# A change to a kernel

A Trainium2 kernel in raw Bass. Each change is traced through the code before it is run; then its result is given, and at the end why.

## The inputs

From the reference program:

~~~python
D_MODEL = 1024
BATCH = 1
SEQ = 256
DEPTH = 2
DEC_BATCH = 8
DEC_SEQ = 1
PAST_LEN = 2048
PAGE_SIZE = 128
N_EVEN = (DEPTH + 1) // 2
N_ODD = DEPTH // 2
MIX_WIDTH = D_MODEL
GLA_HEADS = 4
GLA_VALUE = MIX_WIDTH // 2
GLA_DV = GLA_VALUE // GLA_HEADS
GLA_DK = GLA_DV // 2
GLA_LOWRANK = 16
GATE_NORMALIZER = 16.0
GLA_CHUNK = 64
CONV_CH = MIX_WIDTH - GLA_VALUE
CONV_K = 3
IN0_WIDTHS = (GLA_HEADS * GLA_DK, GLA_HEADS * GLA_DK, GLA_VALUE, GLA_VALUE, GLA_LOWRANK,
              CONV_CH, CONV_CH, CONV_CH)
IN0_DIM = sum(IN0_WIDTHS)
S5_WIDTH = D_MODEL
S5_GROUP = 16
S5_GROUPS = S5_WIDTH // S5_GROUP
S5_STATE = 64
D_FF = 11 * 256
N_EXPERTS = 8
TOP_K = 2
D_FF_EXPERT = 7 * D_MODEL // 2
EPS = 1e-6
kernel_name = "hybrid_gla_shortconv_s5_moe_decode_step"
~~~

The reference program's inputs, by name, type and shape:

~~~text
x_prompt: float32 [1, 256, 1024]
x_sample: float32 [8, 1, 1024]
c_prompt: float32 [1, 1024]
c_sample: float32 [8, 1024]
state_gla: float32 [8, 1, 4, 64, 128]
state_conv: float32 [8, 1, 2, 512]
state_s5_re: float32 [8, 1, 64, 64]
state_s5_im: float32 [8, 1, 64, 64]
w_ada: float32 [2, 1024, 6144]
b_ada: float32 [2, 6144]
g_norm: float32 [2, 4, 1024]
w_in0: float32 [1, 1024, 3088]
w_gate_up: float32 [1, 16, 256]
b_gate_up: float32 [1, 256]
g_head_norm: float32 [1, 128]
w_conv: float32 [1, 3, 512]
w_out0: float32 [1, 1024, 1024]
w_ffn_gate: float32 [1, 1024, 2816]
w_ffn_up: float32 [1, 1024, 2816]
w_ffn_down: float32 [1, 2816, 1024]
w_in1: float32 [1, 1024, 1024]
s5_a_re: float32 [1, 64, 64]
s5_a_im: float32 [1, 64, 64]
s5_log_dt: float32 [1, 64]
s5_b_re: float32 [1, 64, 64, 16]
s5_b_im: float32 [1, 64, 64, 16]
s5_c_re: float32 [1, 64, 16, 64]
s5_c_im: float32 [1, 64, 16, 64]
s5_d: float32 [1, 64, 16]
w_glu: float32 [1, 1024, 2048]
w_router: float32 [1, 1024, 8]
w_exp_gate: float32 [1, 8, 1024, 3584]
w_exp_up: float32 [1, 8, 1024, 3584]
w_exp_down: float32 [1, 8, 3584, 1024]
~~~

## The kernel

This version passes the check below. Parts that the changes do not touch are left out, as marked.

~~~python
from contextlib import ExitStack
import numpy as np
import concourse.bass as bass
from concourse import mybir
ALU = mybir.AluOpType
ACT = mybir.ActivationFunctionType
AX = mybir.AxisListType
F32 = mybir.dt.float32
F32R = mybir.dt.float32r
I32 = mybir.dt.int32
P = 128
D = 1024
KT = D // P
# ... lines 14 to 26 left out
W = 512
NCHK = FFE // W
# ... lines 29 to 31 left out
PIECE = KT * W
RING = 3
HALF = PIECE // 2
# ... lines 35 to 39 left out
OVER = 5
JOBS = EXPERTS + OVER
HALF_JOBS = 5
FULL_JOBS = EXPERTS - 1 - HALF_JOBS
BIG = FULL_JOBS
LOT = 64
BIG_OVER = 32
BIG_SPLIT = BIG - 1
FULL_ROW = LOT
LOT_ROW = FULL_ROW + P * BIG
FIRST_ROW = LOT_ROW + LOT * HALF_JOBS
OVER_ROW = FIRST_ROW + LOT
BIG_ROW = OVER_ROW + P * OVER
ROW_COUNT = BIG_ROW + LOT
# ... lines 54 to 66 left out
SEQ += [("glu", _t) for _t in range(2 * KT)] + [("ada", 22), ("ada", 23)]
TILE_AT = {name: n for n, name in enumerate(SEQ)}
TILES = {name: TILE_AT[(name, 0)] for name in ("out0", "ffn", "down", "in1", "glu")}
TILES["ada1b"] = TILE_AT[("ada", 16)]
GROUPS = [range(i, min(i + 4, FT)) for i in range(0, FT, 4)]
EARLY = (0, 1, 2, 12, 13, 14, 15, 18, 38, 39, 40, 41, 42, 43, 44)
OUT_ORDER = (0, 2, 4, 1, 3, 5)
OUT0_KS = (0, 1, 4, 5, 6, 7, 2, 3)
# ... lines 75 to 80 stand in the diff
DENSE_PIECES = []
for _n, _c in enumerate(IN0_COLS):
    DENSE_PIECES.append((len(PIECES), "in0", 4 * _n))
    PIECES += [(("w_in0", 0, _c), KT, W), _ada_piece(4 + _n)]
for _i in range(2):
    DENSE_PIECES.append((len(PIECES), "out0", 4 * _i))
    PIECES.append((("w_out0", 0, W * _i), KT, W))
_t = 0
for _i in range(0, FF, W):
    for _w in ("w_ffn_gate", "w_ffn_up"):
        DENSE_PIECES.append((len(PIECES), "ffn", _t))
        PIECES.append(((_w, 0, _i), KT, min(W, FF - _i)))
        if _t == 0:
            PIECES += [_ada_piece(i) for i in (10, 11, 12)]
        _t += min(W, FF - _i) // P
PIECES.append(_ada_piece(13))
DOWN_PIECES = []
for _i in range(8):
    if _i == 6:
        DENSE_PIECES.append((len(PIECES), "in1", 0))
        PIECES.append((("w_in1", 0, 0), KT, W))
# ... lines 102 to 104 left out
PIECES.append((("w_in1", 0, W), KT, W))
PIECES += [_ada_piece(i) for i in range(14, 22)]
for _i in range(2):
    for _j in range(2):
        DENSE_PIECES.append((len(PIECES), "glu", 8 * _i + 4 * _j))
        PIECES.append((("w_glu", 0, D * _j + W * _i), KT, W))
# ... lines 111 to 129 left out
for _n in range(HALF_JOBS * NCHK):
# ... lines 131 to 135 left out
    if _c == NCHK - 1:
        if _k + 1 < HALF_JOBS:
# ... lines 138 to 142 left out
def counts_of(names, jobs_before, first):
    counts = {}
    for items, before in ((FIRST_LOT, 0), (MIX, BIG)):
        at = jobs_before(before) + first
# ... lines 147 to 161 left out
def hybrid_trunk(nc, x_prompt, x_sample, c_prompt, c_sample, state_gla, state_conv, state_s5_re, state_s5_im,
                 b_ada, g_norm, w_glr, w_gate_up, b_gate_up, g_head_norm, w_conv, s5_a_re, s5_a_im, s5_log_dt, s5_b_re,
                 s5_b_im, s5_c_re, s5_c_im, s5_d, w_router, dense_rows, expert_rows,
                 y_prompt, y_sample, gla_prompt, conv_last, s5_re_prompt, s5_im_prompt,
                 gla_sample, conv_old, s5_re_sample, s5_im_sample):
    with ExitStack() as ctx:
        ctx.enter_context(nc.allow_non_contiguous_dma(reason="small vectors and states"))
        def sb(name, shape, dt=F32):
            return ctx.enter_context(nc.sbuf_tensor(name, shape, dt))
        def sem(name):
            return ctx.enter_context(nc.semaphore(name))
        ring = [sb(f"ring{i}", [P, PIECE]) for i in range(RING)]
        with ExitStack() as plain:
            plain_hi, plain_lo = ([plain.enter_context(nc.sbuf_tensor(f"plain_{n}{i}", [P, HALF], F32)) for i in range(3)]
                                  for n in ("hi", "lo"))
            plain_parts = plain.enter_context(nc.sbuf_tensor("plain_parts", [P, 2 * KT * T], F32))
        w_hi = [sb(f"w_hi{i}", [P, HALF], F32R) for i in range(3)]
        w_lo = [sb(f"w_lo{i}", [P, HALF], F32R) for i in range(3)]
# ... lines 180 to 194 left out
        modrow = sb("modrow", [P, W])
# ... lines 196 to 210 left out
        bank = [ctx.enter_context(nc.psum_tensor(f"bank{i}", [P, W], F32)) for i in range(8)]
# ... lines 212 to 220 left out
        def view(at, *shape, rows=P):
            assert at + int(np.prod(shape)) <= ARENA
            return shaped(arena[0:rows, at:at + int(np.prod(shape))], shape)
# ... lines 224 to 235 left out
        v_tok = view(V * T, 2, W)
# ... lines 237 to 239 left out
        attn = view(6600, 2, W)
# ... lines 241 to 267 left out
        b_raw = view(9968, 2, W)
# ... lines 269 to 281 left out
        c_steps = [shaped(w[2][:, :], (S5T, 4, 16)) for w in (plain_hi, plain_lo)]
        turn_cos = shaped(fT_flat[:, 0:2048], (KT, 4, CHUNKS))
        turn_sin = shaped(sq_flat[:, 0:2048], (KT, 4, CHUNKS))
        pads, mats = plain_hi[0:2], plain_lo[0:2]
        turns, turn_tmp = (shaped(w[1][:, :], (S5T, CHUNKS)) for w in (plain_hi, plain_lo))
# ... lines 287 to 292 left out
        work = [shaped(plain_parts[:, 1024 * i:1024 * i + 1024], (4, 4, CHUNKS)) for i in range(2)]
        x_in = [shaped(plain_parts[:, 2048 + 584 * i:2632 + 584 * i], (2, 4, CHUNKS + NS + 1)) for i in range(2)]
        decay = [shaped(plain_parts[:, 3216 + 256 * i:3472 + 256 * i], (4, CHUNKS)) for i in range(2)]
# ... lines 296 to 301 left out
        g_act = view(4096, 2, W)
        h_act = view(5120, 2, W)
        h_t = [two(2048 + 2 * W * i, W) for i in range(2)]
        y_job = view(7168, 2, W)
# ... lines 306 to 308 left out
        before = view(9352, P)
# ... lines 310 to 353 left out
        x_raw_b = view(3072, D, rows=LOT)
        xg_raw = shaped(fT_flat[:, 0:512], (KT, LOT))
        xg_b = shaped(fT_flat[:, 512:1024], (KT, LOT))
        x_lots = [arena[LOT * (k % 2):LOT * (k % 2) + LOT, D * (k // 2):D * (k // 2) + D] for k in range(HALF_JOBS)]
# ... lines 358 to 362 left out
        y_lot = view(3072, W)
# ... lines 364 to 369 left out
        x_rows = nc.dram_tensor("x_rows", (ROW_COUNT, D), F32).ap()
        turn_rows = nc.dram_tensor("turn_rows", (2 * P, S5T * CHUNKS), F32).ap()
        y_rows = nc.dram_tensor("y_rows", (ROW_COUNT, D), F32).ap()
        ring_loaded = [sem(f"ring_loaded{i}") for i in range(RING)]
        half_loaded = [sem(f"half_loaded{i}") for i in range(HALVES)]
        c_loaded, vec_loaded, x_loaded, small_loaded, s0_router_loaded = (
            sem(n) for n in ("c_loaded", "vec_loaded", "x_loaded", "small_loaded", "s0_router_loaded"))
        consts_ready, v_step, p_step, a_step, t_step = (
            sem(n) for n in ("consts_ready", "v_step", "p_step", "a_step", "t_step"))
        start_t, start_copied, cs_ready, cs_cleared = (
            sem(n) for n in ("start_t", "start_copied", "cs_ready", "cs_cleared"))
        acc_full, acc_free, row_t, mod_ready = (sem(n) for n in ("acc_full", "acc_free", "row_t", "mod_ready"))
        sq_ready, ms_ready, root_ready, scaled_ready, h_ready, x_ready, pre_ready = (
            sem(n) for n in ("sq_ready", "ms_ready", "root_ready", "scaled_ready", "h_ready", "x_ready", "pre_ready"))
        z_full, z_copied, gate_parts, b_ready, exps_ready, kd_ready, qk_ready = (
            sem(n) for n in ("z_full", "z_copied", "gate_parts", "b_ready", "exps_ready", "kd_ready", "qk_ready"))
        tok_full, tok_copied, att_full, att_masked, ds_full, s_ready = (
            sem(n) for n in ("tok_full", "tok_copied", "att_full", "att_masked", "ds_full", "s_ready"))
        spread_ready, kv_full, kv_added, mixed_o, mixed_y, conv_u = (
            sem(n) for n in ("spread_ready", "kv_full", "kv_added", "mixed_o", "mixed_y", "conv_u"))
        osq_ready, oms_ready, oroot_ready, q_split, o_sample_full = (
            sem(n) for n in ("osq_ready", "oms_ready", "oroot_ready", "q_split", "o_sample_full"))
        s5_loaded, c_raw_loaded, s5_rows_ready, exp_ready, trig_ready, s5_cols_t, s5_cols = (
            sem(n) for n in ("s5_loaded", "c_raw_loaded", "s5_rows_ready", "exp_ready", "trig_ready", "s5_cols_t",
                             "s5_cols"))
        steps_ready, c_now_ready, turns_ready, table_ready, table_saved, turns_loaded, u_cleared, k_cleared, u_first, u_second = (
            sem(n) for n in ("steps_ready", "c_now_ready", "turns_ready", "table_ready", "table_saved",
                             "turns_loaded", "u_cleared", "k_cleared",
                             "u_first", "u_second"))
        b_pad_ready, c_pad_ready, tr_full, b_mat_ready, lag_full, lag_copied, k_full, k_pad_ready, k_mat_ready = (
            sem(n) for n in ("b_pad_ready", "c_pad_ready", "tr_full", "b_mat_ready", "lag_full", "lag_copied", "k_full", "k_pad_ready",
                             "k_mat_ready"))
        w_full, w_used, w_ready, decay_ready, z_ready, xre_ready, xim_ready, xs_ready, y_full, y_used, y_moved = (
            sem(n) for n in ("w_full", "w_used", "w_ready", "decay_ready", "z_ready", "xre_ready", "xim_ready", "xs_ready", "y_full",
                             "y_used", "y_moved"))
        last_copied, s5_t, s5_out, glu_ready, s5_stored = (
            sem(n) for n in ("last_copied", "s5_t", "s5_out", "glu_ready", "s5_stored"))
        logits_full, logits_copied, lg_full, xt_full, xt_copied, moe_consts, lg_ready, sel_ready, pos_full, jobs_ready = (
            sem(n) for n in ("logits_full", "logits_copied", "lg_full", "xt_full", "xt_copied", "moe_consts",
# ... lines 409 to 416 stand in the diff
                             "ht_full", "ht_hi_ready", "ht_lo_ready", "down_done"))
        y_ready, pick_ready, x_zeroed, x_scattered, x_raw_loaded, y_row_stored, y_lots_stored = (
            sem(n) for n in ("y_ready", "pick_ready", "x_zeroed", "x_scattered", "x_raw_loaded",
                             "y_row_stored", "y_lots_stored"))
        y_gathered = [sem(f"y_gathered{b}") for b in range(3)]
        y_weighted, y_mixed, y_ms_ready, y_root_ready, out_ready = (
            sem(n) for n in ("y_weighted", "y_mixed", "y_ms_ready", "y_root_ready", "out_ready"))
        outs_t, outs_copied_act, outs_copied_dve, y_stored = (
            sem(n) for n in ("outs_t", "outs_copied_act", "outs_copied_dve", "y_stored"))
        hid_ready, out_done, down_first = sem("hid_ready"), sem("out_done"), sem("down_first")
        pieces, at = [], 0
# ... lines 428 to 430 left out
        dense_halves = [(i, q, TILE_AT[(name, t + 2 * q + 1)] + 1) for i, name, t in DENSE_PIECES
                        for q in range(pieces[i][2] // 256)]
        DENSE_HALVES = len(dense_halves)
        used, ada_piece = [None] * len(pieces), {}
        for i, ((name, layer, c0, *_), _, _) in enumerate(PIECES):
            if name == "w_ada":
                ada_piece[12 * layer + c0 // W] = i
                used[i] = (acc_full, TILE_AT[("ada", 12 * layer + c0 // W)] + 1)
        for i in range(8):
            used[DOWN_PIECES[i]] = (acc_full, TILES["down"] + i + 1) if i % 2 else (down_first, i // 2 + 1)
        for n, (i, _, _) in enumerate(dense_halves):
            used[i] = (raw_used, n + 1)
        assert None not in used
        PARTS_OF = {"in0": 0, "out0": KT, "ffn": KT + 5, "in1": 2 * KT + 5, "glu": 3 * KT + 5}
        h_parts = two(0, KT, T)
        def slot(i):
            _, k, n = pieces[i]
            return ring[i % RING][:, 0:k * n].rearrange("p (k n) -> p k n", n=n)
        NPIECES = len(pieces)
# ... lines 450 to 459 left out
        def dense_half(n):
            i, q, _ = dense_halves[n]
            return slot(i)[:, :, 256 * q:256 * q + 256], [x[dense_slot(n)][:, :].rearrange("p (k n) -> p k n", n=256)
                                                         for x in (w_hi, w_lo)]
        def split_dense_hi(act, n):
            i, _, _ = dense_halves[n]
            act.wait_ge(ring_loaded[i % RING], 16 * (i // RING + 1))
            if dense_prior(n) is not None:
                act.wait_ge(acc_full, dense_halves[dense_prior(n)][2])
            raw, (hi, _) = dense_half(n)
            act.activation(hi, raw, ACT.Copy).then_inc(hi_ready, 1)
        def split_dense_lo(dve, n):
            dve.wait_ge(hi_ready, n + 1)
            raw, (hi, lo) = dense_half(n)
            dve.tensor_tensor(lo, raw, hi.bitcast(F32), ALU.subtract).then_inc(raw_used, 1)
        kinds = KINDS
        released = {"gate": gate_full, "up": up_full, "down": down_done}
# ... lines 477 to 484 stand in the diff
        NU = 2 * NH
        def unit_count(j, u):
            return NU * j + DENSE_HALVES + u + 1
        def unit_free(eng, s, u):
            kind, c = kinds[u // 4]
            if u % 4 < 3:
                eng.wait_ge(early_units_used, 3 * (EXPERT_PIECES * s + u // 4) + u % 4 + 1)
            else:
                eng.wait_ge(released[kind], NCHK * s + c + 1)
# ... lines 494 to 503 stand in the diff
            dve.tensor_tensor(lo_slots[u % AHEAD], raw_unit(u), hi_slots[u % AHEAD].bitcast(F32),
                              ALU.subtract).then_inc(done, 1)
        def big_unit(item, q):
            return 4 * BIG_PIECES.index((item[0], item[2])) + q
        def mix_count(item, q):
            return DENSE_HALVES + UNIT_AT[item] + q + 1
        def lot_bank(c):
            return bank[2 if c % 2 == 0 else 6]
        def big_slot_free(eng, n):
            if n < AHEAD:
                unit_free(eng, BIG_SPLIT - 1, NU + n - AHEAD)
                return
            p, q = divmod(n - AHEAD, 4)
            if q < 3:
                eng.wait_ge(early_units_used, 3 * (EXPERT_PIECES * BIG_SPLIT + p) + q + 1)
            else:
                name, c = BIG_PIECES[p]
                eng.wait_ge({"big_gate": gate_full, "big_up": up_full, "big_down": down_done}[name], NCHK * BIG_SPLIT + c + 1)
        def for_jobs(eng, job, mix, first_units):
# ... lines 523 to 525 left out
            eng.wait_ge(jobs_ready, 2)
            more = eng.value_load(tabi[0:1, 0:1], min_val=0, max_val=OVER)
            mix(MIX)
            with eng.If(more > 0):
                with eng.Fori(0, more) as k:
# ... lines 531 to 534 left out
        def turned(i):
            half = slice(W * (i % 2), W * (i % 2) + W)
# ... lines 537 to 541 left out
                return x_res[0:NS, 2, half], NS
            return g_rows[2][0:NS, half], NS
        block = ctx.enter_context(nc.Block())
        @block.sync
        def _(sp):
            sp.dma_start(crow[0:1, :], c_prompt).then_inc(c_loaded, 16)
            sp.dma_start(crow[1:NC, :], c_sample).then_inc(c_loaded, 16)
            for i, (src, k, n) in enumerate(pieces):
# ... lines 550 to 563 stand in the diff
                        .then_inc(y_lots_stored, 16)
            def load_x(j):
                sp.wait_ge(x_scattered, 16 * 6)
                if j > 1:
                    sp.wait_ge(gath_full, 2 * (j - 1))
                at = FULL_ROW + P * (j - 1)
                sp.dma_start(x_raw, x_rows[at:at + P, :]).then_inc(x_raw_loaded, 16)
            def rest(j, e):
                for h in range(HALVES, NH):
                    load(j, h, e)
            def first_halves(j, e):
                for h in range(HALVES):
# ... lines 576 to 592 stand in the diff
                e = expert_of(j)
                for h in range(NH):
                    load(j, h, e)
                    if h == HALVES + 3:
                        sp.wait_ge(y_ready, 2 * j)
                        if j == 1:
                            store_lot(FIRST_ROW, y_b)
                        else:
                            at = FULL_ROW + P * (j - 2)
                            sp.dma_start(y_rows[at:at + P, :], y_job.rearrange("q a b -> q (a b)")).then_inc(y_row_stored, 16)
                    if h == HALVES + 24:
                        load_x(j + 1)
            big_expert = expert_of(BIG)
            lot_experts = [expert_of(BIG + 1 + k) for k in range(HALF_JOBS)]
            stream = [item for item in MIX if item[0] in WEIGHTS]
            y_due = {min(UNIT_AT[item] // 2 + 1 + HALVES + 3, NH * EXPERTS - 1): item for item in LAST_DOWN[1:-1]}
            for m in range(NH * BIG, NH * EXPERTS):
                item = stream[(m - NH * BIG) // 2]
                name, k, c = item
# ... lines 612 to 619 stand in the diff
                    sp.dma_start(y_rows[at:at + P, :], y_job.rearrange("q a b -> q (a b)")).then_inc(y_row_stored, 16)
                if m in y_due:
                    item = y_due[m]
                    sp.wait_ge(y_ready, Y_COUNT[item])
                    if item[0] == "big_down":
                        at = FULL_ROW + P * (BIG - 1)
                        sp.dma_start(y_rows[at:at + P, :], y_job.rearrange("q a b -> q (a b)")).then_inc(y_row_stored, 16)
                        store_lot(BIG_ROW, y_b)
                    else:
                        store_lot(LOT_ROW + LOT * (item[1] - 1), y_lot)
            with sp.If(more > 0):
                with sp.Fori(0, more) as k:
                    e = expert_of(k + EXPERTS)
                    at = sp.snap(k * P + OVER_ROW)
                    first_halves(k + EXPERTS, e)
                    sp.wait_ge(gath_full, 2 * k + 2 * BIG)
                    sp.dma_start(x_raw, x_rows[bass.ds(at, P), :]).then_inc(x_raw_loaded, 16)
                    rest(k + EXPERTS, e)
                    sp.wait_ge(y_ready, 2 * k + 2 * EXPERTS + 2)
                    sp.dma_start(y_rows[bass.ds(at, P), :], y_job.rearrange("q a b -> q (a b)")).then_inc(y_row_stored, 16)
            sp.wait_ge(y_row_stored, 16 * more + 16 * BIG)
            sp.wait_ge(y_ready, Y_COUNT[LAST_DOWN[-1]])
            store_lot(LOT_ROW + LOT * (LAST_DOWN[-1][1] - 1), y_lot)
            for b in range(3):
                sp.wait_ge(out_ready, b + 1)
                if b < 2:
                    sp.dma_start(y_prompt[0, P * b:P * b + P, :], x_res[:, b, :]).then_inc(y_stored, 16)
                else:
                    sp.dma_start(y_sample[:, 0, :], x_res[0:NS, b, :]).then_inc(y_stored, 16)
            sp.wait_ge(y_stored, 48)
        @block.gpsimd
        def _(pool):
# ... lines 652 to 689 left out
            pool.wait_ge(acc_full, TILE_AT[("ada", 3)] + 1)
# ... lines 691 to 739 left out
            pool.wait_ge(acc_full, TILES["down"] + KT)
# ... lines 741 to 747 left out
            pool.wait_ge(acc_full, TILES["in1"] + KT)
# ... lines 749 to 773 left out
            pool.dma_start(x_rows.rearrange("(j p) d -> p j d", p=P),
                           zero_rows.unsqueeze(1).broadcast_to([P, ROW_COUNT // P, D])).then_inc(x_zeroed, 16)
            pool.dma_start(y_rows[OVER_ROW:BIG_ROW, :].rearrange("(j p) d -> p j d", p=P),
# ... lines 777 to 779 left out
            for i, (a, b) in enumerate(((s5_re_prompt, s5_re_sample), (s5_im_prompt, s5_im_sample))):
                pool.dma_start(a[0, 0].rearrange("(t g) p -> t (g p)", g=2), out_rows[:, i, :]).then_inc(s5_stored, 16)
                pool.dma_start(b, s_out_rows[:, 2 * i:2 * i + 2, :]).then_inc(s5_stored, 16)
            pool.wait_ge(s5_stored, 64)
            pool.wait_ge(glu_ready, KT)
# ... lines 785 to 810 left out
            def table_of_jobs():
# ... lines 812 to 821 left out
                pool.tensor_scalar(room, rank, FULL_JOBS + 0.5, -float(LOT), ALU.is_ge, ALU.mult)
# ... lines 823 to 825 left out
                pool.tensor_scalar(jump_big, is_big, float(BIG_ROW - FULL_ROW - P * BIG), None, ALU.mult)
# ... lines 827 to 831 left out
                step(pool.tensor_scalar(tmp8, tmp8, float(P - LOT), None, ALU.mult))
# ... lines 833 to 837 left out
                step(pool.tensor_scalar(tmp8, tmp8, -float(LOT), None, ALU.mult))
                step(pool.tensor_tensor(room, room, tmp8, ALU.add))
                step(pool.tensor_scalar(tmp8, is_big, float(LOT), float(P), ALU.mult, ALU.add))
# ... lines 841 to 896 left out
            for b in range(3):
                rows = P if b < 2 else NS
                for i in range(2):
                    pool.indirect_dma_start(x_rows, bass.IndirectOffsetOnAxis(row_i[0:rows, i, b:b + 1], 0),
# ... lines 901 to 904 left out
            pool.wait_ge(y_lots_stored, 32 * (HALF_JOBS + 2))
            for b in range(3):
                rows = P if b < 2 else NS
                for i, to in enumerate((y_first[0:rows, b, :], y_second[b][0:rows, :])):
                    pool.indirect_dma_start(to, None, y_rows, bass.IndirectOffsetOnAxis(row_i[0:rows, i, b:b + 1], 0))\
# ... lines 910 to 913 left out
        def _(act):
# ... lines 915 to 930 left out
            def evac(out, func=ACT.Copy, rows=P, n=T, **more):
                act.wait_ge(acc_full, tile[0] + 1)
                act.activation(out, tile_bank(tile[0])[0:rows, 0:n], func, **more).then_inc(acc_free, 1)
                tile[0] += 1
                for m, (_, _, full) in enumerate(dense_halves):
                    if full == tile[0] and m + 3 < DENSE_HALVES and m + 3 not in EARLY:
                        split_dense_hi(act, m + 3)
            def ada(i):
                if i:
                    act.wait_ge(row_t, i)
                evac(modrow[:, :], n=W)
            def square(k, src):
                act.activation(sq[:, k, :], src, ACT.Square).then_inc(sq_ready, 1)
            def evac_f(k):
                act.wait_ge(acc_full, tile[0] + 1)
# ... lines 946 to 992 left out
            def in0(*ts):
                for t in ts:
# ... lines 995 to 997 left out
                    elif OG <= role < CH_H:
# ... lines 999 to 1029 left out
            def head(h):
                act.wait_ge(acc_full, TILE_AT[("gla", h)] + 1)
# ... lines 1032 to 1126 left out
            for t in range(KT):
# ... lines 1128 to 1132 left out
                if t == 5:
                    act.wait_ge(acc_full, dense_halves[40][2])
# ... lines 1135 to 1173 left out
            act.wait_ge(acc_full, TILES["in1"] + KT)
# ... lines 1175 to 1213 left out
            act.activation(hT[QUAD:2 * QUAD, :, TP:T], y_one[0:QUAD, :, 1, :], ACT.Copy).then_inc(y_moved, 1)
            ada(21)
            act.wait_ge(c_pad_ready, KT)
            act.wait_ge(y_moved, 2)
# ... lines 1218 to 1229 left out
            for group in (range(0, 4), range(4, 8)):
                for t in group:
                    evac(fT[:, t, :])
                for t in (*group, None):
                    if t is not None:
                        evac(zg_sig[:, t % 4, :], ACT.Sigmoid)
                    if t != group[0]:
                        last = group[-1] if t is None else t - 1
                        act.wait_ge(glu_ready, last + 1)
# ... lines 1239 to 1247 left out
            for n in range(6):
# ... lines 1249 to 1252 left out
                act.activation(x_tok[0:rows, n // 2, W * (n % 2):W * (n % 2) + W], bank[n % 4][0:rows, :], ACT.Copy)\
# ... lines 1254 to 1260 left out
            act.wait_ge(lots_turned, 1)
            act.activation(xg_raw.rearrange("q a b -> q (a b)"), bank[7][:, :], ACT.Copy).then_inc(xg_lots_ready, 1)
            def job(j, s, after):
# ... lines 1264 to 1266 left out
                for u in range(NU):
                    kind, c = kinds[u // 4]
                    unit_free(act, s, u)
                    if u + AHEAD < NU:
                        split_hi(act, j, s, u + AHEAD)
                    elif after == "full":
                        split_hi(act, j + 1, s + 1, u + AHEAD - NU)
# ... lines 1274 to 1282 left out
                    if h == NH - 4:
                        ht_hi(NCHK - 1)
                    if h in (NH - 4, NH - 3) and after != "alone":
                        xg_hi(s + 1, h - (NH - 4))
                    if after == "mix" and h == NH - 3:
                        act.wait_ge(lots_turned, 2)
                        act.wait_ge(y_lots_stored, 32)
                        act.activation(xg_b.rearrange("q a b -> q (a b)"), bank[1][:, :], ACT.Copy).then_inc(xg_lots_ready, 1)
                        act.wait_ge(lots_turned, 3)
                        act.activation(xg_raw.rearrange("q a b -> q (a b)"), bank[3][:, :], ACT.Copy).then_inc(xg_lots_ready, 1)
                    if h == NH - 1:
                        if after == "alone" or s:
                            act.wait_ge(y_row_stored, 16 * s)
                        act.activation(y_job[:, 0, :], bank[4][:, :], ACT.Copy).then_inc(y_ready, 1)
            def mix(items):
                for item in items:
                    name, k, c = item
                    if name in ("big_gate", "big_up", "big_down"):
# ... lines 1301 to 1307 stand in the diff
                        act.wait_ge(raw_used, mix_count(item, 3))
                        act.activation(g_act_lot[:, c % 2, :], lot_bank(c)[:, 0:256], ACT.Silu).then_inc(g_ready, 1)
                    if name == "big_gate":
                        act.wait_ge(gate_full, NCHK * BIG_SPLIT + c + 1)
                        act.activation(g_act[:, c % 2, :], bank[0][:, :], ACT.Silu)
                        act.activation(g_act_b[:, c % 2, :], bank[1][:, 0:256], ACT.Silu).then_inc(g_ready, 1)
                    if name == "big_turn":
                        act.wait_ge(ht_full, TURN_AT[item])
# ... lines 1316 to 1320 left out
                    if name == "x":
                        act.wait_ge(lots_turned, k + 2)
                        act.activation(xg_raw.rearrange("q a b -> q (a b)"), bank[6][:, :], ACT.Copy).then_inc(xg_lots_ready, 1)
                    if item in Y_COUNT:
# ... lines 1325 to 1331 left out
                        else:
                            act.wait_ge(raw_used, mix_count(item, 3))
# ... lines 1334 to 1370 left out
        def _(dve):
# ... lines 1372 to 1648 left out
            dve.wait_ge(acc_full, TILES["ffn"] + 2 * FT)
# ... lines 1650 to 1787 left out
            ins.then_inc(y_moved, 1)
# ... lines 1789 to 1793 left out
            for t in range(KT):
# ... lines 1795 to 1797 left out
                dve.tensor_tensor(fT[:, t, :], fT[:, t, :], zg_sig[:, t % 4, :], ALU.mult).then_inc(glu_ready, 1)
# ... lines 1799 to 1879 left out
            def mix(items):
                for item in items:
                    name, k, c = item
                    if name in ("big_gate", "big_up", "big_down"):
                        for q in range(4):
                            n, u = UNIT_AT[item] + q, big_unit(item, q)
                            dve.wait_ge(hi_ready, unit_count(BIG_SPLIT, u))
                            dve.tensor_tensor(lo_slots[u % AHEAD], raw_unit(n), hi_slots[u % AHEAD].bitcast(F32),
                                              ALU.subtract).then_inc(big_lo_ready, 1)
# ... lines 1889 to 1943 left out
        def _(pe):
# ... lines 1945 to 1947 left out
            def mm(out, lhsT, rhs, start, stop):
                return pe.matmul(out, lhsT, rhs, start=start, stop=stop, skip_group_check=True)
# ... lines 1950 to 1962 left out
            def loaded(i):
                pe.wait_ge(ring_loaded[i % RING], 16 * (i // RING + 1))
# ... lines 1965 to 1969 left out
            def ada_part(w, out, ks):
# ... lines 1971 to 1973 left out
                if k == KT - 1:
                    ins.then_inc(acc_full, 1)
# ... lines 1976 to 1992 left out
            def dense(tiles, product=None, squares=False, first=0):
                for t in range(first, first + tiles):
                    if t % 2 == 0:
                        n = dense_half_no[0]
                        dense_half_no[0] += 1
                        pe.wait_ge(raw_used, n + 1)
# ... lines 1999 to 2001 left out
                    for at, k in enumerate(ks):
# ... lines 2003 to 2006 left out
                        for a, b in ((0, 0), (1, 0), (0, 1)):
                            ins = mm(out, w[b][:, k, c:c + P], h_parts[a][:, k, :], at == a == b == 0,
                                     at == KT - 1 and b == 1)
                    ins.then_inc(acc_full, 1)
# ... lines 2011 to 2048 left out
            for k in range(KT):
                pe.wait_ge(h_ready, k + 1)
                ins = mm(out[0:LOWRANK, 0:T], glr_w[:, k, :], hT[:, k, :], k == 0, k == KT - 1)
            ins.then_inc(acc_full, 1)
            ada(4)
            dense(1, first=2)
            pe.wait_ge(acc_free, TILE_AT[("glr", 0)] + 1)
            for a in range(2):
                mm(bank[6 + a][:, 0:T], gate_up_w[:, P * a:P * a + P], pT[0:LOWRANK, GLR, :], True, True)\
                    .then_inc(z_full, 1)
            dense(1, first=3)
            dense(1, first=4)
            ada_rows(4)
            dense(1, first=5)
            ada(5)
            dense(2, first=6)
            dense(1, first=8)
# ... lines 2066 to 2075 left out
            dense(1, first=9)
            ada(6)
            dense(1, first=10)
# ... lines 2079 to 2089 left out
            dense(1, first=11)
            dense(1, first=12)
            ada_rows(6)
            pe.wait_ge(qk_ready, 1)
            for b in range(2):
                pe.wait_ge(tok_copied, 4 + b)
                for h in (0, 2, 1, 3):
                    rows, a = slice(64 * (h % 2), 64 * (h % 2) + 64), h // 2
                    cols_ = slice(P * b, P * b + P)
                    ins = mm(bank[6 + b][:, P * h:P * h + P], pT[rows, K_ + a, cols_], pT[rows, Q + a, cols_], True, True)
# ... lines 2100 to 2102 left out
            dense(1, first=13)
            ada(7)
            dense(1, first=14)
            for c in range(NCH):
                b, rows = c // 2, slice(64 * (c % 2), 64 * (c % 2) + 64)
                if c == 2:
                    dense(1, first=15)
# ... lines 2110 to 2113 left out
                for a in range(2):
                    ins = mm(bank[(4, 6, 7, 4)[c]][:, 256 * a:256 * a + 256], kd_tok[rows, b, P * a:P * a + P],
                             v_tok[rows, b, 256 * a:256 * a + 256], True, True)
                ins.then_inc(ds_full, 1)
            def kv(n):
# ... lines 2119 to 2124 left out
                for g in range(2):
                    ins = mm(bank[(6, 7, 4, 6)[n]][64 * g:64 * g + 64, :], ks_tok[:, P * a + 64 * g:P * a + 64 * g + 64],
                             spread_v[:, g, 4 * u:4 * u + 4, :].rearrange("p s v -> p (s v)"), True, True)
                ins.then_inc(kv_full, 1)
            dense(1, first=16)
            ada_rows(7)
            dense(1, first=17)
# ... lines 2132 to 2134 left out
            dense(1, first=18)
            kv(2)
            dense(1, first=19)
            kv(3)
            dense(1, first=20)
            pe.wait_ge(kv_added, H)
            pe.wait_ge(q_split, 1)
            for a in range(2):
                for i in range(NS):
                    at = 2 * (NS * a + i)
                    ins = mm(bank[4][:, at:at + 2], s0[:, i, a, :], q_halves[:, a, i, :], True, True)
            ins.then_inc(o_sample_full, 1)
            ada_rows(8)
            def head_mean_square(h):
# ... lines 2149 to 2151 left out
                mm(bank[(6, 7, 4, 6)[h]][:, 0:T], ones[:, :], sq_flat[:, T * h:T * h + T], True, True).then_inc(oms_ready, 1)
            for h in range(H):
                if h:
                    dense(1, first=20 + h)
# ... lines 2156 to 2158 left out
                for b in range(2):
                    mm(out[:, P * b:P * b + P], v_tok[:, b, P * h:P * h + P], attn[:, b, P * h:P * h + P], b == 0, False)
                for c in range(1, NCH):
                    ins = mm(out[:, CH * c:CH * c + CH], s_chunk[rows, c - 1, a, :], pT[rows, Q + a, CH * c:CH * c + CH],
                             False, c == NCH - 1)
                ins.then_inc(acc_full, 1)
# ... lines 2165 to 2192 left out
            for i in range(4):
                outs = [next_tile()[:, 0:T] for _ in range(2)]
                for half in range(2):
# ... lines 2196 to 2199 left out
                    for j, out in enumerate(outs):
                        ins = product(out, w, P * j, hid, kts, half == 0, half == 1)
                        if half == 1:
                            ins.then_inc(acc_full, 1)
# ... lines 2204 to 2224 left out
            def lag_products(k):
                if k:
                    pe.wait_ge(k_pad_ready, k)
                for i in range(2):
                    for r in range(4):
                        pair = c_now[:, i, 4 * k + r // 2 * 2:4 * k + r // 2 * 2 + 2, :].rearrange("q t o -> q (t o)")
                        ins = mm(bank[3][QUAD * r:QUAD * r + QUAD, 0:P], pair, b_pad[k % 2][:, i, r, :], i == 0, i == 1)
# ... lines 2232 to 2235 left out
            def chunk_sums(k):
# ... lines 2237 to 2241 left out
                for i in range(2):
                    for r in range(4):
                        ins = mm(bank[1 + i][:, n * r:n * r + n], b_mat[k % 2][:, i, r, :], u_in[:, k, r, NS:], True, True)
                ins.then_inc(w_full, 1)
            def outputs(k):
# ... lines 2247 to 2251 left out
                for r in range(4):
                    out = bank[4][:, n * r:n * r + n]
                    mm(out, k_mat[k % 2][:, r, :, :].rearrange("q s m -> q (s m)"), u_in[:, k, r, 0:n], True, False)
                    for i in range(2):
                        ins = mm(out, c_pad[k % 2][:, i, r, :], x_in[k % 2][:, i, r, 0:n], False, i == 1)
# ... lines 2257 to 2294 left out
            dense(10, first=2)
# ... lines 2296 to 2305 left out
            for k in range(KT):
                pe.wait_ge(h_ready, 3 * KT + k + 1)
                ins = mm(bank[7][0:EXPERTS, 0:T], router_w[:, k, :], hT[:, k, :], k == 0, k == KT - 1)
# ... lines 2309 to 2327 left out
            for b in range(3):
                out = bank[7][:, EXPERTS * b:EXPERTS * b + EXPERTS]
                for a in range(b + 1):
                    mm(out, (before if a == b else ones[:, :]), sel[:, a, :], a == 0, a == b)
            for a in range(3):
                ins = mm(bank[7][:, 24:32], ones[:, :], sel[:, a, :], a == 0, a == 2)
            ins.then_inc(pos_full, 1)
            def gather_first():
                pe.wait_ge(pick_ready, 1)
                for k in range(KT):
                    for b in range(3):
                        ins = mm(bank[7][:, LOT * k:LOT * k + LOT], x_tok[:, b, P * k:P * k + P], pick[:, b, 0:LOT],
                                 b == 0, b == 2)
                ins.then_inc(lots_turned, 1)
# ... lines 2342 to 2349 left out
            def turn_lot(out, x, at):
                for k in range(KT):
                    ins = pe.transpose(out[:, LOT * k:LOT * k + LOT], x[:, P * k:P * k + P],
                                       ident[at:at + LOT, at:at + LOT])
                ins.then_inc(lots_turned, 1)
            PASSES = ((0, 0), (1, 0), (0, 1))
            def hidden_lot(out, u, q, raw_done=None):
                w = [x[u % AHEAD].rearrange("p (k n) -> p k n", n=W) for x in (hi_slots, lo_slots)]
                for k in range(2):
                    for a, b in PASSES:
                        ins = mm(out[:, :], xg[a][:, 2 * q + k, :], w[b][:, k, :], q == k == a == b == 0,
                                 q == 3 and k == 1 and b == 1)
                        if raw_done and k == a == b == 0:
# ... lines 2363 to 2369 stand in the diff
                                 w[:, k, 256 * g:256 * g + 256], q == k == 0, q == 3 and k == 1)
                return ins
            def down_lot(u, c, q, raw_done=None):
                w = [x[u % AHEAD] for x in (hi_slots, lo_slots)]
                for a, b in PASSES:
                    for half in range(2):
                        ins = mm(bank[4 + half][:, :], h_t[c % 2][a][:, P * q:P * q + P], w[b][:, W * half:W * half + W],
                                 c == q == a == b == 0, c == NCHK - 1 and q == 3 and b == 1)
                        if raw_done and a == b == half == 0:
                            ins.then_inc(raw_done, 1)
                return ins
# ... lines 2381 to 2387 stand in the diff
                def ready(u):
                    pe.wait_ge(raw_used, unit_count(j, u))
                def hidden(kind, c, full):
                    first = 4 * kinds.index((kind, c))
                    out = bank[2 * (c % 2) + (kind == "up")]
                    for q in range(3):
                        ready(first + q)
                        hidden_lot(out, first + q, q).then_inc(early_units_used, 1)
                    ready(first + 3)
                    hidden_lot(out, first + 3, 3).then_inc(full, 1)
# ... lines 2398 to 2404 left out
                def down(c, halves=(0, 1)):
                    pe.wait_ge(ht_lo_ready, NCHK * j + c + 1)
                    first = 4 * kinds.index(("down", c))
                    for half in halves:
                        ready(first + 2 * half)
                        down_lot(first + 2 * half, c, 2 * half).then_inc(early_units_used, 1)
                        ready(first + 2 * half + 1)
                        down_lot(first + 2 * half + 1, c, 2 * half + 1).then_inc(down_done if half else early_units_used, 1)
# ... lines 2413 to 2418 left out
                    if c >= 2:
                        pe.wait_ge(h_act_ready, NCHK * j + c - 1)
                    hidden("gate", c, gate_full)
                    turn_h(c - 1)
                    hidden("up", c, up_full)
                    down(c - 1, (0, 1) if c < NCHK - 1 else (0,))
                if after != "alone":
# ... lines 2426 to 2432 stand in the diff
                down(NCHK - 1)
# ... lines 2434 to 2440 stand in the diff
                    name, k, c = item
                    n = UNIT_AT.get(item)
                    if name == "gate" and c == 0:
                        pe.wait_ge(xg_lots_ready, k + 2 if k else 1)
                    if name in ("gate", "up"):
                        for q in range(4):
                            loaded_unit(n + q)
                            hidden_pair(lot_bank(c), 256 * (name == "up"), xg_raw, n + q, q).then_inc(raw_used, 1)
# ... lines 2449 to 2454 left out
                    if name == "down":
# ... lines 2456 to 2458 left out
                        for q in range(4):
                            loaded_unit(n + q)
                            down_pair(bank[7], h_raw[c % 2], n + q, c, q).then_inc(raw_used, 1)
                    if name == "x":
                        turn_lot(bank[6], x_lots[k - 1], LOT * ((k - 1) % 2))
                    if name == "x_full":
                        turn_x(0, (4, 5))
                    if name in ("big_gate", "big_up"):
# ... lines 2467 to 2472 left out
                        for q in range(4):
                            u = big_unit(item, q)
                            pe.wait_ge(big_lo_ready, u + 1)
                            done = early_units_used if q < 3 else up_full if up else gate_full
                            hidden_lot(bank[0], u, q, raw_done=raw_used).then_inc(done, 1)
# ... lines 2478 to 2484 left out
                    if name == "big_down":
# ... lines 2486 to 2491 left out
                        for q in range(4):
                            u = big_unit(item, q)
                            pe.wait_ge(big_lo_ready, u + 1)
                            down_lot(u, c, q, raw_done=raw_used).then_inc(early_units_used if q < 3 else down_done, 1)
# ... lines 2496 to 2502 left out
            for i in range(10):
# ... lines 2504 to 2506 left out
                for q in range(4):
# ... lines 2508 to 2510 left out
                    elif i < 6:
                        ins = mm(out[:, at], coefG[3][:, k, 0:1].broadcast_to([P, P]), ident[:, :], True, True)
                    elif i < 8:
# ... lines 2514 to 2517 left out
_INS = ["x_prompt", "x_sample", "c_prompt", "c_sample", "state_gla", "state_conv", "state_s5_re", "state_s5_im",
        "b_ada", "g_norm", "w_glr", "w_gate_up", "b_gate_up", "g_head_norm", "w_conv", "s5_a_re", "s5_a_im",
        "s5_log_dt", "s5_b_re", "s5_b_im", "s5_c_re", "s5_c_im", "s5_d", "w_router", "dense_rows", "expert_rows"]
# ... lines 2521 to 2542 left out
def laid_out(inputs):
# ... lines 2544 to 2551 left out
    rows = np.empty((EXPERTS, 2 * EXPERT_PIECES, P, HALF), gate.dtype)
    for m, (kind, c) in enumerate(KINDS):
        if kind == "down":
            piece = down[:, W * c:W * c + W, :].reshape(EXPERTS, 2, 2, P, D)
        else:
            piece = (gate if kind == "gate" else up)[:, :, W * c:W * c + W].reshape(EXPERTS, 2, 4, P, W)
        rows[:, 2 * m:2 * m + 2] = piece.transpose(0, 1, 3, 2, 4).reshape(EXPERTS, 2, P, HALF)
    out["expert_rows"] = rows.reshape(-1, HALF)
# ... lines 2560 to 2578 left out
~~~

## The check

Each version is built for the chip and then run in the instruction-level simulator with its race detector on. The run must end, and the outputs must be finite and agree with the reference within bounds. A version can fail by a data race, a semaphore race, a deadlock, NaN or inf, wrong values, a read of memory that it has not written, or a refusal by the build. The simulator fills memory that was never written with NaN and refuses most reads of bytes that still belong to an earlier tile.

## Change 1, to the kernel above

~~~diff
--- before.py
+++ after.py
@@ -75,6 +75,8 @@
 ROWS = ["are", "aim", "dr", "th", "turns", "hi", "lo", "mag", "sin", "cos", "abre", "abim", "den", "fre", "fim", "tmp"]
 EXPERT_PIECES = 3 * NCHK
 HALVES = 7
+SPARE = 10
+DEEP = HALVES + SPARE
 def _ada_piece(i):
     return (("w_ada", i // 12, W * (i % 12)), KT, W)
 PIECES = [_ada_piece(i) for i in range(4)]
@@ -409,8 +411,8 @@
                              "lg_ready", "sel_ready", "pos_full", "jobs_ready"))
         part_hi, part_lo = sem("part_hi"), sem("part_lo")
         routed = sem("routed")
-        x_lots_loaded, lots_turned, xg_lots_ready, big_lo_ready = (
-            sem(n) for n in ("x_lots_loaded", "lots_turned", "xg_lots_ready", "big_lo_ready"))
+        early_loaded, lots_turned, xg_lots_ready, big_lo_ready = (
+            sem(n) for n in ("early_loaded", "lots_turned", "xg_lots_ready", "big_lo_ready"))
         early_units_used, hi_ready, raw_used = (sem(n) for n in ("early_units_used", "hi_ready", "raw_used"))
         gath_full, xg_hi_ready, xg_lo_ready, gate_full, up_full, g_ready, h_act_ready, ht_full, ht_hi_ready, ht_lo_ready, down_done = (
             sem(n) for n in ("gath_full", "xg_hi_ready", "xg_lo_ready", "gate_full", "up_full", "g_ready", "h_act_ready",
@@ -477,8 +479,28 @@
         NH = 2 * EXPERT_PIECES
         half_ring = [ring[(NPIECES + i // 2) % RING][:, HALF * (i % 2):HALF * (i % 2) + HALF] for i in range(2 * RING)]
         half_ring.append(hT[:, :, :].rearrange("p a b -> p (a b)")[:, 0:HALF])
+        spare = [plain_hi[2], plain_lo[2], plain_hi[0], plain_lo[0], plain_hi[1], plain_lo[1]]
+        spare = [view(4096, HALF), *(x[:, :] for x in spare), plain_parts[:, 0:HALF], plain_parts[:, HALF:2 * HALF],
+                 view(6144, HALF)]
+        first_buffers = [*half_ring[0:2], *spare, *half_ring[2:HALVES]]
+        assert len(first_buffers) == DEEP
+        def ring_place(h):
+            return (h - 2 * SPARE) % HALVES
         def loaded_count(j, h):
-            return 16 * (NH // HALVES) * j + 16 * (h // HALVES + 1)
+            return 16 * (NH // HALVES) * j + 16 * ((h - 2 * SPARE) // HALVES + 1)
+        def is_spare(m):
+            return m < 2 * DEEP and 2 <= m % DEEP < 2 + SPARE
+        def first_place(m):
+            return m % DEEP if m % DEEP < 2 else m % DEEP - SPARE
+        def first_buffer(m):
+            return first_buffers[m % DEEP] if m < 2 * DEEP + 2 else half_ring[ring_place(m)]
+        def wait_first_half(eng, m):
+            if is_spare(m):
+                eng.wait_ge(early_loaded, 16 * SPARE * (m // DEEP + 1))
+            elif m < 2 * DEEP + 2:
+                eng.wait_ge(half_loaded[first_place(m)], 16 * ((m if m < 2 else m - SPARE if m < 2 + DEEP else m - 2 * SPARE) // HALVES + 1))
+            else:
+                eng.wait_ge(half_loaded[ring_place(m)], loaded_count(0, m))
         UNIT = HALF // 2
         hi_slots, lo_slots = ([w[i // 2][:, UNIT * (i % 2):UNIT * (i % 2) + UNIT] for i in range(6)] for w in (w_hi, w_lo))
         AHEAD = 6
@@ -494,10 +516,12 @@
         def last_unit(kind, c):
             return 4 * kinds.index((kind, c)) + 3
         def raw_unit(u):
-            return half_ring[u // 2 % HALVES][:, UNIT * (u % 2):UNIT * (u % 2) + UNIT]
+            return half_ring[ring_place(u // 2)][:, UNIT * (u % 2):UNIT * (u % 2) + UNIT]
+        def lot_unit(n):
+            return first_buffer(n // 2)[:, UNIT * (n % 2):UNIT * (n % 2) + UNIT] if n < NU else raw_unit(n)
         def split_hi(act, j, s, u):
             if u % 2 == 0:
-                act.wait_ge(half_loaded[u // 2 % HALVES], loaded_count(j, u // 2))
+                act.wait_ge(half_loaded[ring_place(u // 2)], loaded_count(j, u // 2))
             act.activation(hi_slots[u % AHEAD], raw_unit(u), ACT.Copy).then_inc(hi_ready, 1)
         def split_lo(dve, s, u, done):
             dve.wait_ge(hi_ready, unit_count(s, u))
@@ -550,14 +574,27 @@
                 if i >= RING:
                     sp.wait_ge(*used[i - RING])
                 sp.dma_start(slot(i), src).then_inc(ring_loaded[i % RING], 16)
-            def load(j, h, e, first=False):
-                if not first:
-                    sp.wait_ge(raw_used, unit_count(j, 2 * (h - HALVES) + 1))
-                elif h < 2 * RING:
-                    sp.wait_ge(*used[NPIECES - RING + h // 2])
+            def load(j, h, e):
+                sp.wait_ge(raw_used, unit_count(j, 2 * (h - HALVES) + 1))
+                sp.dma_start(half_ring[ring_place(h)], expert_rows[bass.ds(e * (NH * P) + P * h, P), :])\
+                    .then_inc(half_loaded[ring_place(h)], 16)
+            glu_tiles = dense_halves[-1][2]
+            spare_free = [[(s5_stored, 64), (y_moved, 2)]]
+            for n in (DENSE_HALVES - 3, DENSE_HALVES - 2, DENSE_HALVES - 1):
+                spare_free += [[(acc_full, dense_halves[n][2])]] * 2
+            spare_free += [[(acc_full, glu_tiles)]] * 2 + [[(glu_ready, KT)]]
+            def load_first(h):
+                if h >= DEEP:
+                    sp.wait_ge(raw_used, unit_count(0, 2 * (h - (DEEP if h < 2 * DEEP + 2 else HALVES)) + 1))
+                elif is_spare(h):
+                    for what, n in spare_free[h - 2]:
+                        sp.wait_ge(what, n)
+                elif first_place(h) < 2 * RING:
+                    sp.wait_ge(*used[NPIECES - RING + first_place(h) // 2])
                 else:
                     sp.wait_ge(xt_full, 6)
-                sp.dma_start(half_ring[h % HALVES], expert_rows[bass.ds(e * (NH * P) + P * h, P), :]).then_inc(half_loaded[h % HALVES], 16)
+                sp.dma_start(first_buffer(h), expert_rows[P * h:P * h + P, :])\
+                    .then_inc(early_loaded if is_spare(h) else half_loaded[first_place(h) if h < 2 * DEEP + 2 else ring_place(h)], 16)
             def store_lot(rows, src):
                 for i in range(2):
                     sp.dma_start(y_rows[rows:rows + LOT, W * i:W * i + W], src[LOT * i:LOT * i + LOT, :])\
@@ -576,17 +613,15 @@
                     load(j, h, e)
             def expert_of(n):
                 return sp.value_load(tabi[0:1, bass.ds(n + 1, 1)], min_val=0, max_val=EXPERTS - 1)
-            for h in range(HALVES):
-                load(0, h, 0, first=True)
-            for h in range(HALVES, NH):
-                load(0, h, 0)
+            for h in range(NH):
+                load_first(h)
                 if h == HALVES + 26:
                     load_x(1)
-            sp.dma_start(x_raw_b, x_rows[BIG_ROW:BIG_ROW + LOT, :]).then_inc(x_lots_loaded, 16)
+            sp.dma_start(x_raw_b, x_rows[BIG_ROW:BIG_ROW + LOT, :]).then_inc(early_loaded, 16)
             for at in range(0, LOT * HALF_JOBS, P):
                 n = min(P, LOT * HALF_JOBS - at)
                 sp.dma_start(arena[0:n, D * (at // P):D * (at // P) + D], x_rows[LOT_ROW + at:LOT_ROW + at + n, :])\
-                    .then_inc(x_lots_loaded, 16)
+                    .then_inc(early_loaded, 16)
             sp.wait_ge(jobs_ready, 2)
             more = sp.value_load(tabi[0:1, 0:1], min_val=0, max_val=OVER)
             for j in range(1, FULL_JOBS):
@@ -612,8 +647,8 @@
                 sp.wait_ge(raw_used, unit_count(0, 2 * (m - HALVES) + 1))
                 h = 2 * kinds.index((name[4:] if k is None else name, c)) + m % 2
                 e = big_expert if k is None else lot_experts[k - 1]
-                sp.dma_start(half_ring[m % HALVES], expert_rows[bass.ds(e * (NH * P) + P * h, P), :])\
-                    .then_inc(half_loaded[m % HALVES], 16)
+                sp.dma_start(half_ring[ring_place(m)], expert_rows[bass.ds(e * (NH * P) + P * h, P), :])\
+                    .then_inc(half_loaded[ring_place(m)], 16)
                 if m == NH * BIG + HALVES + 3:
                     sp.wait_ge(y_ready, 2 * BIG)
                     at = FULL_ROW + P * (BIG - 2)
@@ -1301,7 +1336,7 @@
                         for q in range(4):
                             n, u = UNIT_AT[item] + q, big_unit(item, q)
                             if q % 2 == 0:
-                                act.wait_ge(half_loaded[n // 2 % HALVES], loaded_count(0, n // 2))
+                                act.wait_ge(half_loaded[ring_place(n // 2)], loaded_count(0, n // 2))
                             big_slot_free(act, u)
                             act.activation(hi_slots[u % AHEAD], raw_unit(n), ACT.Copy).then_inc(hi_ready, 1)
                     if name == "up":
@@ -2363,7 +2398,7 @@
                             ins.then_inc(raw_done, 1)
                 return ins
             def hidden_pair(out, at, x, u, q):
-                w = raw_unit(u).rearrange("p (k n) -> p k n", n=W)
+                w = lot_unit(u).rearrange("p (k n) -> p k n", n=W)
                 for k in range(2):
                     for g in range(2):
                         ins = mm(out[LOT * g:LOT * g + LOT, at:at + 256], x[:, 2 * q + k, :],
@@ -2381,7 +2416,7 @@
             def down_pair(out, h, u, c, q):
                 at = P * (q % 2) + LOT * (q // 2)
                 for g in range(2):
-                    ins = mm(out[LOT * g:LOT * g + LOT, :], h[:, at:at + LOT], raw_unit(u)[:, W * g:W * g + W],
+                    ins = mm(out[LOT * g:LOT * g + LOT, :], h[:, at:at + LOT], lot_unit(u)[:, W * g:W * g + W],
                              c == q == 0, c == NCHK - 1 and q == 3)
                 return ins
             def job(j, s, after):
@@ -2426,7 +2461,7 @@
                     turn_x(s + 1)
                 turn_h(NCHK - 1)
                 if after == "mix":
-                    pe.wait_ge(x_lots_loaded, 16 * (1 + (HALF_JOBS + 1) // 2))
+                    pe.wait_ge(early_loaded, 16 * (2 * SPARE + 1 + (HALF_JOBS + 1) // 2))
                     turn_lot(bank[1], x_raw_b, 0)
                     turn_lot(bank[3], x_lots[0], 0)
                 down(NCHK - 2, (1,))
@@ -2434,7 +2469,10 @@
             def mix(items):
                 def loaded_unit(n):
                     if n % 2 == 0:
-                        pe.wait_ge(half_loaded[n // 2 % HALVES], loaded_count(0, n // 2))
+                        if n < NU:
+                            wait_first_half(pe, n // 2)
+                        else:
+                            pe.wait_ge(half_loaded[ring_place(n // 2)], loaded_count(0, n // 2))
                 if items is MIX:
                     pe.wait_ge(xg_lo_ready, 2 * BIG_SPLIT + 2)
                 for item in items:
~~~

### Trace

1. The hunks in order.
 - Constants: SPARE = 10, DEEP = 17.
 - Semaphores: `x_lots_loaded` is renamed `early_loaded`.
 - Helpers: ten spare buffers of 2048 columns (arena 4096..6143 and 6144..8191, the six `plain_hi`/`plain_lo` tensors, two halves of `plain_parts`), `ring_place`, a shifted `loaded_count`, `first_buffer`, `wait_first_half`.
 - `raw_unit`, `split_hi`: index through `ring_place`; `lot_unit` is new.
 - SP: `load` loses its first-load branch; `load_first` serves job 0 with `spare_free` waits; the lot-row loads count on `early_loaded`.
 - SP stream, ACT `big_*`, PE `hidden_pair`, `down_pair`, `job`, `loaded_unit`: new indices and counts.

2. Constants. FFE = 3584 gives NCHK = 7, EXPERT_PIECES = 21, NH = 42, NU = 84. FULL_JOBS = 8 - 1 - 5 = 2, so BIG = 2. `first_buffers` has 2 + 10 + 5 = 17 entries, so the assert holds.

3. Do writer and reader of job 0 agree on the place? Loads 0, 1 go to ring places 0, 1; 2..11 to the spares; 12..16 to places 2..6; 17, 18 to 0, 1; 19..28 to the spares; 29..33 to 2..6; 34, 35 to 0, 1 (`m < 2 * DEEP + 2`, 34 % 17 = 0). Then `ring_place(36)` = 16 % 7 = 2, up to 40 -> 6 and 41 -> 0. The reader uses the same `first_buffer`, through `lot_unit` where `n < NU`.

4. Counts on `half_loaded`. Place 0 receives 0, 17, 34, 41.
 - m = 17: (17 - 10)//7 + 1 = 2, so 32.
 - m = 34: 14//7 + 1 = 3, so 48.
 - m = 41: `loaded_count(0, 41)` = 16 * (21//7 + 1) = 64, the fourth load.

 Place 2 receives 12, 29, 36. The waits are 16, then (29 - 20)//7 + 1 = 2 giving 32, then 16//7 + 1 = 3 giving 48. All agree.

5. Does the seam into job 1 hold? `ring_place(0)` = -20 % 7 = 1, and `loaded_count(1, 0)` = 96 + 16 * (-3 + 1) = 64. Place 1 has had 1, 18, 35, so this is its fourth load. For h = 6 the place is 0 and the count 96 + 16 * (-2 + 1) = 80, the fifth load there. In the stream m = 84 gives place 1 and 16 * (64//7 + 1) = 160: three loads in job 0, six in job 1, then the tenth. Since 42 is a multiple of 7, every later job repeats this.

6. Is each buffer released before its reload? `load_first(17)` waits for `unit_count(0, 1)`, the end of half 0. 34 waits for half 17, and 35 for half 18. 36 uses HALVES and waits for half 29, the previous holder of place 2; 41 waits for half 34. `load(1, 0)` waits for `unit_count(1, -13)` = DENSE_HALVES + 72, which is unit 71, half 35, the previous holder of place 1. PE increments `raw_used` once per lot unit on its last matmul, and the Trainium skill's tensor-engine page says matmuls complete in program order, so every count covers the earlier units.

7. Can different increments meet a wait on `early_loaded`? The first-round wait is 160, all ten loads. The second round's first load, 19, waits for half 2, whose reader already waited for 160; nothing else can fill that count. The second wait is 320, all twenty. The lot-row loads follow `load_first(41)`, which waits for half 34, past the 320 wait. `job` waits for 16 * (20 + 1 + 3) = 384; the row loop runs at 0, 128, 256, three trips, and `x_raw_b` is the one. No intermediate value is used, which the skill's DMA page would warn against.

8. The aliasing of `plain_hi`/`plain_lo` with `w_hi`/`w_lo`. The plain stack closes before `w_hi` is allocated, so they share bytes. Dense halves number 12 + 4 + 22 + 4 + 8 = 50 if in1 has two pieces, as `EARLY` and `dense_halves[40]` suggest. With three slots taken in turn, halves 47, 48, 49 sit in slots 2, 0, 1. `spare` lists pair 2, pair 0, pair 1, and `spare_free` waits for the `acc_full` values of DENSE_HALVES - 3, - 2, - 1: the same order. `dense_slot` itself is left out. The plain parts wait for `glu_tiles`, tile 15 of glu plus one, after the last dense reader of `h_parts`.

9. Do job 1's splits overwrite raw weights still in `w_hi`? `split_hi` for its unit 0 waits for `half_loaded[1]` at 64, so for `load(1, 0)`, so for half 35. The last spare is half 28, so PE has read every spare by then. `split_lo` waits for `hi_ready` and is ordered behind that.

10. `g_act` (4096), `h_act` (5120) and `y_job` (7168) are written in job 1 after PE results of job 1, so after half 28. `h_t` likewise. `xg` for job 1 is written after the `x_full` transposes. Where `x_full` stands in FIRST_LOT is left out; the parts' last use is half 27. Its row load was held until half 26 before the change, so a place late in the list is likely, though not printed.

11. `load_x(1)` now follows `load_first(33)`, which waits only for half 16, where it used to wait for half 26. If `x_raw` lay inside columns 4096..8191, it would land on halves 19 or 28. Its definition is left out (lines 306 to 308 among others), so nothing printed shows an overlap. The lot buffers `h_raw`, `g_act_lot` and `y_b` are in the same position.

12. Arena spares against earlier use. Columns 4096.. wait for `s5_stored` 64, four stores of 16 as printed on the pool queue, and `y_moved` 2, one increment on ACT and one on DVE. Columns 6144.. wait for `glu_ready` KT, where DVE finishes with `zg_sig`. Both match the last users visible.

13. Deadlock? The waits at h = 2..11 concern S5 stores and glu work, whose weights SP has already loaded. h = 12..15 wait on `used` of the last pieces, and h = 16 on `xt_full`. None needs a first-lot load. `load_x(1)` stalls SP on `x_scattered`, a routing result. No cycle appears.

14. Operands: `view(4096, HALF)` has the form of `view(3072, W)`, a [P, n] F32 access pattern; `plain_parts` has 4224 columns, enough for 4096. No memory is added. `first_halves` and `rest` call `load(j, h, e)` without the dropped argument.

15. Weighing. Every printed index, count and release agrees, over job 0, the seam and the stream. The riskiest access is the raw weight load into the `w_hi`/`w_lo` bytes; it is closed ahead by the `acc_full` waits of `spare_free` and behind by `raw_used` on half 35 in `load`. What remains is a possible race through the unseen place of `x_raw` or a lot buffer. The forecast is a pass.

Verdict before the run: it passes the check (chance of passing: 73 in 100).

### Result

The version passed the check. It also gave the right result on a Trainium2 chip.

## Why change 1 passed

A near version failed with a semaphore race:

~~~text
SemaphoreRace: PE (I-12380) waits for semaphore $103 half_loaded0 >= 16, which can be met by SP (I-168) (incremented it to 16) and also by SP (I-195) (incremented it to 32): on hardware the wait may pass after either.
~~~

From that version to this one:

~~~diff
--- before.py
+++ after.py
@@ -492,5 +492,5 @@
             return m < 2 * DEEP and 2 <= m % DEEP < 2 + SPARE
         def first_place(m):
-            return m % DEEP if m % DEEP < 2 else (m - 2 * SPARE) % HALVES
+            return m % DEEP if m % DEEP < 2 else m % DEEP - SPARE
         def first_buffer(m):
             return first_buffers[m % DEEP] if m < 2 * DEEP + 2 else half_ring[ring_place(m)]
~~~

The easiest place to break is the first pass over the ring. A ring half's buffer comes from `first_buffers[m % DEEP]`, but its semaphore and release wait come from `first_place(m)`. The ten spares shift the ring by 10 in the first 17 halves, so halves 12 to 16 sit in `half_ring[2:HALVES]`. The line `return m % DEEP if m % DEEP < 2 else m % DEEP - SPARE` gives them places 2 to 6, matching their buffers.

The near version used `(m - 2 * SPARE) % HALVES`. For half 13 this is -7 % 7 = 0, though its buffer is `half_ring[3]`. Halves 0 and 13 then both increment `half_loaded0`, and `load_first(13)` has no wait on PE's use of half 0 or on the completion of its load. PE's first wait for 16 could thus be met by either: I-168, which brings it to 16, is half 0's load, and I-195, which brings it to 32, is half 13's. For halves 29 to 33 both formulas give 2 to 6, so the place itself was wrong only in the first pass.

The rule is the message's: a wait that different increments can meet. The Trainium skill's DMA page agrees that two DMAs in flight on one semaphore can pass a wait before the first has landed. In the passing version the second increment of place 0 is half 17, whose load waits on `raw_used` for half 0.

The trace in hindsight. The forecast was right. Step 4 decided it, pairing places 0 and 2 with their loads and counts, with step 3 for the buffers and step 6 for the order before half 17.

Steps 8 (`dense_slot`, the in1 pieces), 10 (where `x_full` stands) and 11 (where `x_raw` lies) rested on left-out lines and said so. The passing check settles in the simulator that the early `load_x(1)` and the arena spares raise no race there. On the chip one right result is reported; it does not prove every order of completion safe.

To carry over. When extra buffers shift a ring for its first passes only, check for every ring half of those passes that the index choosing its semaphore and release wait names the same place as its buffer, and that every second load's increment of that semaphore is ordered after the wait of the first one's reader or after the first one's increment, unless the wait takes the total of all those loads.
